# A change to a kernel

A Trainium2 kernel in Tile. Each change is traced through the code before it is run; then its result is given, and at the end why.

## The reference

~~~python
import jax, jax.numpy as jnp
from jax import lax
import numpy as np
D_MODEL = 1024
BATCH = 1
SEQ = 1024
DEPTH = 1
EPS = 1e-6
MLA_HEADS = 8
MLA_NOPE = 64
MLA_ROPE = 32
MLA_VDIM = 64
MLA_Q_RANK = 384
MLA_KV_RANK = 256
MLA_QK = MLA_NOPE + MLA_ROPE
MLA_WIDTH = MLA_HEADS * MLA_VDIM
ROPE_THETA = 10000.0
Q_BLOCK = 128
GLA_HEADS = 4
GLA_DK = D_MODEL // 2
GLA_DV = D_MODEL
GLA_HK = GLA_DK // GLA_HEADS
GLA_HV = GLA_DV // GLA_HEADS
GLA_GATE_RANK = 16
GLA_GATE_NORM = 16.0
GLA_CHUNK = 64
SPLITS = (MLA_Q_RANK, MLA_KV_RANK, MLA_ROPE, MLA_WIDTH,
          GLA_DK, GLA_DK, GLA_DV, GLA_GATE_RANK, GLA_DV,
          D_MODEL, D_MODEL)
D_IN = sum(SPLITS)
kernel_name = 'hybrid_mla_gla_block'
def rmsnorm(x, g):
    xf = x.astype(jnp.float32)
    y = xf * lax.rsqrt(jnp.mean(xf * xf, axis=-1, keepdims=True) + EPS)
    return (y * g.astype(jnp.float32)).astype(x.dtype)
def rope_tables(positions):
    half = MLA_ROPE // 2
    freqs = ROPE_THETA ** (-jnp.arange(half, dtype=jnp.float32) / half)
    ang = positions.astype(jnp.float32)[..., None] * freqs
    return jnp.cos(ang)[:, :, None, :], jnp.sin(ang)[:, :, None, :]
def apply_rope(x, cos, sin):
    half = MLA_ROPE // 2
    x1 = x[..., :half].astype(jnp.float32)
    x2 = x[..., half:].astype(jnp.float32)
    return jnp.concatenate([x1 * cos - x2 * sin, x2 * cos + x1 * sin], axis=-1).astype(x.dtype)
def mla_attention(q, k, v):
    B, S, H, _ = q.shape
    nb = S // Q_BLOCK
    scale = MLA_QK ** -0.5
    qb = q.reshape(B, nb, Q_BLOCK, H, MLA_QK).transpose(1, 0, 2, 3, 4)
    kpos = jnp.arange(S)
    def block(args):
        i, qi = args
        s = jnp.einsum('bqhd,bkhd->bhqk', qi, k, preferred_element_type=jnp.float32) * scale
        qpos = i * Q_BLOCK + jnp.arange(Q_BLOCK)
        s = jnp.where(kpos[None, :] <= qpos[:, None], s, -jnp.inf)
        p = jax.nn.softmax(s, axis=-1)
        return jnp.einsum('bhqk,bkhd->bqhd', p.astype(v.dtype), v)
    o = lax.map(block, (jnp.arange(nb), qb))
    return o.transpose(1, 0, 2, 3, 4).reshape(B, S, H, MLA_VDIM)
def gla_chunked(q, k, v, log_a):
    B, S, H, DK = q.shape
    DV = v.shape[-1]
    C = GLA_CHUNK
    N = S // C
    def chunks(t):
        return t.reshape(B, N, C, H, t.shape[-1]).transpose(1, 0, 3, 2, 4).astype(jnp.float32)
    qc = chunks(q) * (DK ** -0.5)
    kc, vc, gc = chunks(k), chunks(v), chunks(log_a)
    b = jnp.cumsum(gc, axis=3)
    b_last = b[:, :, :, -1:, :]
    q_in = qc * jnp.exp(b)
    k_in = kc * jnp.exp(-b)
    k_st = kc * jnp.exp(b_last - b)
    causal = jnp.tril(jnp.ones((C, C), jnp.float32))
    attn = jnp.einsum('nbhid,nbhjd->nbhij', q_in, k_in) * causal
    o_intra = jnp.einsum('nbhij,nbhjv->nbhiv', attn, vc)
    def step(state, inp):
        q_i, k_i, v_i, dec = inp
        o = jnp.einsum('bhid,bhdv->bhiv', q_i, state)
        state = dec[:, :, 0, :, None] * state + jnp.einsum('bhjd,bhjv->bhdv', k_i, v_i)
        return state, o
    s0 = jnp.zeros((B, H, DK, DV), jnp.float32)
    _, o_inter = lax.scan(step, s0, (q_in, k_st, vc, jnp.exp(b_last)))
    o = o_intra + o_inter
    return o.transpose(1, 0, 3, 2, 4).reshape(B, S, H, DV)
def setup_inputs(seed: int = 0) -> dict:
    key = jax.random.key(seed)
    ks = jax.random.split(key, 20)
    def w(k, shape, fan_in):
        return jax.random.normal(k, shape, jnp.float32) * fan_in ** -0.5
    def gain(k, shape):
        return 1.0 + 0.02 * jax.random.normal(k, shape, jnp.float32)
    x = jax.random.normal(ks[0], (BATCH, SEQ, D_MODEL), jnp.float32)
    positions = (jnp.arange(SEQ, dtype=jnp.int32)[None, :]
                 + jax.random.randint(ks[1], (BATCH, 1), 0, 64, dtype=jnp.int32))
    return {
        'x': x,
        'positions': positions,
        'g_in': gain(ks[2], (DEPTH, D_MODEL)),
        'w_in': w(ks[3], (DEPTH, D_MODEL, D_IN), D_MODEL),
        'g_q': gain(ks[4], (DEPTH, MLA_Q_RANK)),
        'w_uq': w(ks[5], (DEPTH, MLA_Q_RANK, MLA_HEADS * MLA_QK), MLA_Q_RANK),
        'g_kv': gain(ks[6], (DEPTH, MLA_KV_RANK)),
        'w_ukv': w(ks[7], (DEPTH, MLA_KV_RANK, MLA_HEADS * (MLA_NOPE + MLA_VDIM)), MLA_KV_RANK),
        'w_gla_gate': w(ks[8], (DEPTH, GLA_GATE_RANK, GLA_DK), GLA_GATE_RANK),
        'b_gla_gate': 0.01 * jax.random.normal(ks[9], (DEPTH, GLA_DK), jnp.float32),
        'g_gla': gain(ks[10], (DEPTH, GLA_HV)),
        'w_proj_mla': w(ks[11], (DEPTH, MLA_WIDTH, D_MODEL), MLA_WIDTH),
        'w_proj_gla': w(ks[12], (DEPTH, GLA_DV, D_MODEL), GLA_DV),
        'w_out': w(ks[13], (DEPTH, D_MODEL, D_MODEL), D_MODEL),
        'g_final': gain(ks[14], (D_MODEL,)),
    }
def reference(x, positions, g_in, w_in, g_q, w_uq, g_kv, w_ukv, w_gla_gate, b_gla_gate,
              g_gla, w_proj_mla, w_proj_gla, w_out, g_final):
    B, S, _ = x.shape
    cos, sin = rope_tables(positions)
    split_points = [int(p) for p in np.cumsum(SPLITS)[:-1]]
    for l in range(DEPTH):
        h = rmsnorm(x, g_in[l])
        proj = h @ w_in[l]
        (c_q, c_kv, k_r, z_mla, q_g, k_g, v_g, a_lr, z_gla,
         gate_mla, gate_gla) = jnp.split(proj, split_points, axis=-1)
        q = (rmsnorm(c_q, g_q[l]) @ w_uq[l]).reshape(B, S, MLA_HEADS, MLA_QK)
        q = jnp.concatenate([q[..., :MLA_NOPE], apply_rope(q[..., MLA_NOPE:], cos, sin)], axis=-1)
        kv = (rmsnorm(c_kv, g_kv[l]) @ w_ukv[l]).reshape(B, S, MLA_HEADS, MLA_NOPE + MLA_VDIM)
        k_nope, v_mla = kv[..., :MLA_NOPE], kv[..., MLA_NOPE:]
        k_rope = apply_rope(k_r[:, :, None, :], cos, sin)
        k = jnp.concatenate([k_nope, jnp.broadcast_to(k_rope, (B, S, MLA_HEADS, MLA_ROPE))], axis=-1)
        o_mla = mla_attention(q, k, v_mla).reshape(B, S, MLA_WIDTH)
        y_mla = (o_mla * jax.nn.silu(z_mla)) @ w_proj_mla[l]
        log_a = jax.nn.log_sigmoid((a_lr @ w_gla_gate[l] + b_gla_gate[l]).astype(jnp.float32)) / GLA_GATE_NORM
        o_gla = gla_chunked(q_g.reshape(B, S, GLA_HEADS, GLA_HK),
                            k_g.reshape(B, S, GLA_HEADS, GLA_HK),
                            v_g.reshape(B, S, GLA_HEADS, GLA_HV),
                            log_a.reshape(B, S, GLA_HEADS, GLA_HK))
        o_gla = rmsnorm(o_gla, g_gla[l]).astype(x.dtype).reshape(B, S, GLA_DV)
        y_gla = (o_gla * jax.nn.silu(z_gla)) @ w_proj_gla[l]
        merged = jax.nn.sigmoid(gate_mla) * y_mla + jax.nn.sigmoid(gate_gla) * y_gla
        x = x + merged @ w_out[l]
    return rmsnorm(x, g_final)
_drawn_inputs = setup_inputs
def setup_inputs(seed=0):
    import zlib
    import numpy as np
    out = dict(_drawn_inputs(seed))
    spreads = {}
    factors = {'g_in': 4.277,
     'g_q': 8.0,
     'g_kv': 8.0,
     'b_gla_gate': 37.368,
     'g_gla': 30.802,
     'g_final': 8.284}
    for name, (base, spread) in spreads.items():
        noise = np.random.default_rng([zlib.crc32(name.encode()), seed]).standard_normal(out[name].shape)
        drawn = base * np.exp(spread * noise) if base else spread * noise
        out[name] = __import__('jax').numpy.asarray(drawn.astype(out[name].dtype))
    for name, factor in factors.items():
        out[name] = (out[name] * factor).astype(out[name].dtype)
    return out
~~~

## The kernel

This version passes the check below. Parts that the changes do not touch are left out, as marked.

~~~python
from contextlib import ExitStack
import concourse.bass as bass
import concourse.tile as tile
from concourse import mybir
from concourse._compat import with_exitstack
F32 = mybir.dt.float32
F32R = mybir.dt.float32r
BF16 = mybir.dt.bfloat16
I32 = mybir.dt.int32
AF = mybir.ActivationFunctionType
ALU = mybir.AluOpType
PSUM = bass.MemoryType.PSUM
DRAM = bass.MemoryType.DRAM
P = 128
D = 1024
T = 1024
TH = 512
KT = 8
EPS = 1e-6
HEADS = 8
SCALE = 96 ** -0.5
DKS = 128 ** -0.5
NEG = -1e30
V_GIN, V_GQ, V_GKV, V_GGLA, V_B, V_FREQ, V_SGN = 0, 8, 11, 13, 15, 19, 20
NVEC = 22
U_MISC, U_Q, U_K, U_ZG, U_CQ, U_CKV, U_ZM, U_GM, U_GG = 0, 1, 5, 9, 17, 20, 22, 26, 34
NUNIT = 42
INV2PI = 0.15915494309189535
MAGIC = 12582912.0
# ... lines 30 to 32 left out
PI_CLAMP = 3.1415925
HALF_PI = 1.5707963267948966
@with_exitstack
def hybrid_mla_gla_block_kernel(ctx: ExitStack, tc: tile.TileContext, x, xt, pos, vec, gfin, wf, wv, wgate,
                                wuqr, wqk, wuv, wpm, wpg, wo, idn_d, msk_d, rst_d, onh_d, spread_d, out):
    nc = tc.nc
    R = lambda ap: ap.bitcast(F32)
    def pool(name, bufs=1, space=None, stack=ctx, **kw):
        if space is not None:
            kw["space"] = space
        kw["reuse_waits"] = "tile"
        return stack.enter_context(tc.tile_pool(name=name, bufs=bufs, **kw))
    def mk(pl, shape, dt, tag, bufs=None):
        kw = {} if bufs is None else {"bufs": bufs}
        return pl.tile(shape, dt, tag=tag, name=tag, **kw)
    cst = pool("cst")
    wrp = pool("wraw", 3)
    whp = pool("whi", 3)
    wlp = pool("wlo", 2)
    xgp = pool("xg")
    up = pool("u")
    dram = pool("spill", 1, DRAM)
    pj = pool("pj", 3, PSUM)
    state = {"n": 0}
    def load_w(src, shape, lo_engine=None):
        n = shape[0] * shape[1] if len(shape) == 2 else shape[0] * shape[1] * shape[2]
        def view(t):
            f = t[:, 0:n]
            if len(shape) == 2:
                return f.rearrange("p (a b) -> p a b", a=shape[0])
            return f.rearrange("p (a b c) -> p a b c", a=shape[0], b=shape[1])
        raw = mk(wrp, [P, 1024], F32, "wraw")
        nc.sync.dma_start(out=view(raw), in_=src)
        hi = mk(whp, [P, 1024], F32R, "whi")
        nc.scalar.copy(out=hi[:, 0:n], in_=raw[:, 0:n])
        lo = mk(wlp, [P, 1024], F32R, "wlo")
        eng = lo_engine or nc.vector
        eng.tensor_tensor(out=lo[:, 0:n], in0=raw[:, 0:n], in1=R(hi[:, 0:n]), op=ALU.subtract)
        return view(hi), view(lo)
    def mm3(ps, pairs):
        n = len(pairs)
        for i, ((ah, al), (bh, bl)) in enumerate(pairs):
            nc.tensor.matmul(out=ps, lhsT=ah, rhs=bh, start=(i == 0), stop=False)
            nc.tensor.matmul(out=ps, lhsT=ah, rhs=bl, start=False, stop=False)
        for i, ((ah, al), (bh, bl)) in enumerate(pairs):
            nc.tensor.matmul(out=ps, lhsT=al, rhs=bh, start=False, stop=(i == n - 1))
    def split(hi, lo, src, lo_engine=None):
        nc.scalar.copy(out=hi, in_=src)
        (lo_engine or nc.vector).tensor_tensor(out=lo, in0=src, in1=R(hi), op=ALU.subtract)
    vecs = mk(cst, [P, NVEC], F32, "vecs")
    nc.sync.dma_start(out=vecs, in_=vec)
    def vcol(base, i=0):
        return vecs[:, base + i:base + i + 1]
    def load_xg(h):
        xh = mk(xgp, [P, KT, TH], F32R, "xh")
        xl = mk(xgp, [P, KT, TH], F32R, "xl")
# ... lines 89 to 102 left out
    idr = mk(cst, [P, P], F32R, "idr")
# ... lines 104 to 107 left out
    nc.scalar.copy(out=wgs[0:96, :], in_=gates_raw[0:96, 0:512])
# ... lines 109 to 111 left out
    msk = mk(cst, [P, 3, P], F32, "msk")
# ... lines 113 to 115 left out
    onh = mk(cst, [P, 256], F32R, "onh")
    nc.vector.tensor_copy(out=onh, in_=onh_raw[:, 0:256])
    spr_raw = mk(wrp, [P, 1024], F32, "wraw")
    nc.sync.dma_start(out=spr_raw[0:16, 0:512], in_=spread_d)
    spr = mk(cst, [16, 4, P], F32R, "spr")
    nc.vector.tensor_copy(out=spr, in_=spr_raw[0:16, 0:512].rearrange("p (a b) -> p a b", a=4))
    onec = mk(cst, [P, 1], F32, "onec")
    nc.vector.memset(onec, 1.0)
    one2 = mk(cst, [P, 2], F32, "one2")
    nc.vector.memset(one2, 1.0)
    hpi = mk(cst, [P, 1], F32, "hpi")
    nc.vector.memset(hpi, HALF_PI)
    mhalf = mk(cst, [P, 8], F32, "mhalf")
    nc.vector.memset(mhalf, -0.5)
    ggh = mk(cst, [P, 2], F32, "ggh")
    nc.vector.tensor_scalar(out=ggh, in0=vecs[:, V_GGLA:V_GGLA + 2], scalar1=0.5, scalar2=None, op0=ALU.mult)
    junk = mk(cst, [P, D], BF16, "junk")
    gst = [mk(cst, [P, 256], F32, f"gst{g}") for g in range(4)]
    ugd = dram.tile([8, P, TH], F32, tag="ugd", name="ugd")
    gtd = dram.tile([16, P, TH], F32, tag="gtd", name="gtd")
    vsp = dram.tile([P, 4, HEADS, P], F32R, tag="vsp", name="vsp")
    ksp = dram.tile([HEADS, 64, 2, TH], F32R, tag="ksp", name="ksp")
    def rsqrt_cols(dst, ssq, inv_n):
        n = ssq.shape[-1]
        ms = mk(up, [P, n], F32, f"ms{n}", bufs=2)
        nc.vector.tensor_scalar(out=ms, in0=ssq, scalar1=inv_n, scalar2=EPS, op0=ALU.mult, op1=ALU.add)
        nc.gpsimd.tensor_tensor(out=dst, in0=ms, in1=mhalf[:, 0:n], op=ALU.pow)
    def bcast_row(cols, dst):
        ps = mk(pj, [P, TH], F32, "pj")
        for t in range(4):
            nc.tensor.matmul(out=ps[:, t * P:(t + 1) * P], lhsT=cols[:, t:t + 1].broadcast_to([P, P]), rhs=idn,
                             start=True, stop=True)
        nc.scalar.copy(out=dst, in_=ps)
    for h in range(2):
        ssq = mk(up, [P, 4], F32, "ssq")
        for t in range(4):
            xr = mk(wrp, [P, 1024], F32, "wraw")
            nc.sync.dma_start(out=xr, in_=x[h, t])
            nc.scalar.activation(junk, xr, AF.Square, accum_out=ssq[:, t:t + 1])
        rcol = mk(up, [P, 4], F32, "rcol")
        rsqrt_cols(rcol, ssq, 1.0 / D)
        rbc = mk(up, [P, TH], F32, "rbc")
        bcast_row(rcol, rbc)
        xh, xl = xg.pop(h) if h in xg else load_xg(h)
        def proj(w, nk=KT):
            wh, wl = w
            ps = mk(pj, [P, TH], F32, "pj")
            mm3(ps, [((wh[:, k, :], wl[:, k, :]), (xh[:, k, :], xl[:, k, :])) for k in range(nk)])
            return ps
        def silu2(ps, dst, tmp_pool):
            zr = mk(tmp_pool, [P, TH], F32, "zr")
            nc.vector.tensor_tensor(out=zr, in0=ps, in1=rbc, op=ALU.mult)
            th = mk(tmp_pool, [P, TH], F32, "th")
            nc.scalar.activation(th, zr, AF.Tanh, scale=0.5)
            nc.vector.scalar_tensor_tensor(out=dst, in0=th, scalar=onec, in1=zr, op0=ALU.add, op1=ALU.mult)
        def gate(i, tmp_pool):
            ps = proj(load_w(wf[U_GM + i], (8, 128)))
            zr = mk(tmp_pool, [P, TH], F32, "zr")
            nc.vector.tensor_tensor(out=zr, in0=ps, in1=rbc, op=ALU.mult)
            th = mk(tmp_pool, [P, TH], F32, "th")
            nc.scalar.activation(th, zr, AF.Tanh, scale=0.5)
            nc.sync.dma_start(out=gtd[i], in_=th)
        krr = mk(up, [P, TH], F32, "krr")
        with ExitStack() as gs:
# ... lines 180 to 189 left out
            S = []
# ... lines 191 to 204 left out
            for g in range(4):
# ... lines 206 to 274 left out
                oraw = mk(gp2, [P, 4, 256], F32, "oraw")
                oss = mk(gp2, [P, 4], F32, "oss")
                for cp in range(2):
                    ups = mk(gps, [P, 2, 256], F32, "ups")
                    ops = mk(gps, [P, 2, 256], F32, "ops", bufs=2)
                    for a in range(2):
                        c = 2 * cp + a
                        cs = slice(c * P, (c + 1) * P)
                        if not (h == 1 and c == 3):
                            mm3(ups[:, a, :], [((kth[:, cs], ktl[:, cs]), (vh[:, c, :], vl[:, c, :]))])
                        prs = [((ath[:, c, :], atl[:, c, :]), (vh[:, c, :], vl[:, c, :]))]
                        if sh is not None:
                            prs.append(((qh[:, cs], ql[:, cs]), (sh, sl)))
                        mm3(ops[:, a, :], prs)
                        nc.scalar.copy(out=oraw[:, c, :], in_=ops[:, a, :])
                        nc.scalar.activation(junk[:, 0:256], oraw[:, c, :], AF.Square, accum_out=oss[:, c:c + 1])
                        if h == 1 and c == 3:
                            continue
                        sm = mk(gp2, [P, 256], F32, "sm")
                        if st is None:
                            nc.vector.tensor_copy(out=sm, in_=ups[:, a, :])
                        else:
                            nc.vector.tensor_tensor(out=sm, in0=ups[:, a, :], in1=st, op=ALU.add)
                        if c == 3:
                            nc.vector.tensor_scalar(out=gst[g], in0=sm, scalar1=dec[:, 4:5], scalar2=None, op0=ALU.mult)
                        else:
                            st = mk(gp2, [P, 256], F32, "st")
                            nc.vector.tensor_scalar(out=st, in0=sm, scalar1=dec[:, c + 1:c + 2], scalar2=None,
                                                    op0=ALU.mult)
                            sh = mk(gp2, [P, 256], F32R, "sh")
# ... lines 305 to 324 left out
        um = mk(up, [P, 4, TH], F32, "um")
        with ExitStack() as as_:
# ... lines 327 to 346 left out
            nc.scalar.activation(cn, tn, AF.Sin, scale=-1.0, bias=hpi)
            def latent(u0, n, gbase, width, tag):
                raws = mk(pp, [P, 3, TH], F32, "craw")
                sq = mk(pp, [P, TH], F32, "csq")
# ... lines 351 to 373 left out
                hi = mk(ap, [P, n, TH], F32R, "chi" + tag)
                lo = mk(ap, [P, n, TH], F32R, "clo" + tag)
                for i in range(n):
                    nc.vector.scalar_tensor_tensor(out=raws[:, i, :], in0=raws[:, i, :], scalar=vcol(gbase, i), in1=fb,
                                                   op0=ALU.mult, op1=ALU.mult)
                    split(hi[:, i, :], lo[:, i, :], raws[:, i, :], nc.gpsimd)
                return hi, lo
            kvh, kvl = latent(U_CKV, 2, V_GKV, 256, "k")
            qqh, qql = latent(U_CQ, 3, V_GQ, 384, "q")
            def rotate(raw, rows):
                sw = mk(pp, [P, TH], F32, "sw")
                nc.vector.stream_shuffle(out=sw[rows], in_=raw[rows], mask=[(i + 16) % 32 for i in range(32)])
                nc.gpsimd.tensor_tensor(out=sw[rows], in0=sw[rows], in1=sn[rows], op=ALU.mult)
                nc.vector.tensor_tensor(out=raw[rows], in0=raw[rows], in1=cn[rows], op=ALU.mult)
                nc.vector.tensor_tensor(out=raw[rows], in0=raw[rows], in1=sw[rows], op=ALU.add)
            kb = [mk(ap, [P, 2, T], F32R, f"kb{i}") for i in range(2)]
            rotate(krr, slice(96, 128))
            krs = mk(pp, [P, 2, TH], F32R, "krs")
            split(krs[96:128, 0, :], krs[96:128, 1, :], krr[96:128])
            tks = slice(h * TH, (h + 1) * TH)
            for i in range(2):
                nc.scalar.copy(out=kb[i][64:96, :, tks], in_=R(krs[96:128]))
                if h == 1:
                    nc.gpsimd.dma_start(out=kb[i][64:96, :, 0:TH], in_=krsp)
                nc.vector.tensor_copy(out=kb[i][96:98, 0, 0:nk * P], in_=onec[96:98].broadcast_to([2, nk * P]))
            if h == 0:
                krsp = dram.tile([32, 2, TH], F32R, tag="krsp", name="krsp")
                nc.gpsimd.dma_start(out=krsp, in_=krs[96:128])
            w = load_w(wuqr, (2, 3, 128))
            qr = mk(ap, [P, 2, 2, TH], F32R, "qr")
            for j in range(2):
                ps = mk(pj, [P, TH], F32, "pj")
                mm3(ps, [((w[0][:, j, k, :], w[1][:, j, k, :]), (qqh[:, k, :], qql[:, k, :])) for k in range(3)])
                qrr = mk(pp, [P, TH], F32, "qrr")
                nc.scalar.copy(out=qrr, in_=ps)
                rotate(qrr, slice(0, P))
                split(qr[:, j, 0, :], qr[:, j, 1, :], qrr)
            vm = mk(ap, [P, 4, HEADS, P], F32R, "vm")
            w = load_w(wuv, (2, 512))
            for t in range(4):
                ts_ = slice(t * P, (t + 1) * P)
                ps = mk(pj, [P, TH], F32, "pj")
                mm3(ps, [((kvh[:, k, ts_], kvl[:, k, ts_]), (w[0][:, k, :], w[1][:, k, :])) for k in range(2)])
                pv = ps.rearrange("p (a b) -> p a b", a=HEADS)
                nc.scalar.copy(out=vm[:, t, :, 0:64], in_=pv)
                nc.vector.tensor_tensor(out=vm[:, t, :, 64:128], in0=pv, in1=R(vm[:, t, :, 0:64]), op=ALU.subtract)
            if h == 0:
                nc.gpsimd.dma_start(out=vsp, in_=vm)
            ps_.close()
            lp = pool("loop", 1, stack=as_)
            ap2 = pool("att2", 2, stack=as_)
            ap3 = pool("att3", 3, stack=as_)
            rs = mk(aps_, [P, TH], F32, "rs")
            for j in range(4):
                w = load_w(wqk[j], (5, 128))
                qps = mk(pj, [P, TH], F32, "pj")
                mm3(qps, [((w[0][:, k, :], w[1][:, k, :]), (qqh[:, k, :], qql[:, k, :])) for k in range(3)])
                kps = mk(pj, [P, TH], F32, "pj")
                mm3(kps, [((w[0][:, 3 + k, :], w[1][:, 3 + k, :]), (kvh[:, k, :], kvl[:, k, :])) for k in range(2)])
                if h == 1:
                    vo = mk(ap2, [P, 4, 2, P], F32R, "vo")
                    nc.gpsimd.dma_start(out=vo, in_=vsp[:, :, 2 * j:2 * j + 2, :])
                for e in range(2):
                    hd = 2 * j + e
                    es = slice(64 * e, 64 * e + 64)
                    kk = kb[e]
                    nc.scalar.copy(out=kk[0:64, 0, tks], in_=kps[es])
                    nc.vector.tensor_tensor(out=kk[0:64, 1, tks], in0=kps[es], in1=R(kk[0:64, 0, tks]), op=ALU.subtract)
                    if h == 0:
                        nc.gpsimd.dma_start(out=ksp[hd], in_=kk[0:64, :, 0:TH])
                    else:
                        nc.gpsimd.dma_start(out=kk[0:64, :, 0:TH], in_=ksp[hd])
                    qt = mk(ap2, [P, 2, TH], F32R, "qt")
                    nc.scalar.copy(out=qt[0:64, 0, :], in_=qps[es])
                    nc.vector.tensor_tensor(out=qt[0:64, 1, :], in0=qps[es], in1=R(qt[0:64, 0, :]), op=ALU.subtract)
                    rr = slice(32 * (hd % 4), 32 * (hd % 4) + 32)
                    nc.gpsimd.tensor_copy(out=qt[64:96], in_=R(qr[rr, hd // 4]))
                    mx = mk(ap2, [P, 4, 2], F32, "mx")
                    for t in range(4):
                        parts = []
                        if h == 1:
                            parts.append((0, TH))
                        parts.append((h * TH, (t + 1) * P))
                        for b, (k0, n) in enumerate(parts):
                            ps = mk(aps_, [P, TH], F32, "sc", bufs=3)
                            nc.tensor.matmul(out=ps[:, 0:n], lhsT=qt[0:96, 0, t * P:(t + 1) * P],
                                             rhs=kk[0:96, 0, k0:k0 + n], start=True, stop=True)
                            if b == len(parts) - 1:
                                nc.vector.tensor_tensor(out=ps[:, n - P:n], in0=ps[:, n - P:n], in1=msk[:, 1, :],
                                                        op=ALU.add)
                            nc.vector.reduce_max(mx[:, t, b:b + 1], ps[:, 0:n], axis=mybir.AxisListType.X)
                    if h == 1:
                        m1 = mk(ap2, [P, 4, 1], F32, "m1")
                        nc.vector.tensor_tensor(out=m1, in0=mx[:, :, 0:1], in1=mx[:, :, 1:2], op=ALU.max)
                    else:
                        m1 = mx[:, :, 0:1]
                    mt = mk(ap2, [P, 4, 2], F32R, "mt")
                    nc.vector.tensor_scalar(out=mt[:, :, 0:1], in0=m1, scalar1=-1.0, scalar2=None, op0=ALU.mult)
                    nc.vector.scalar_tensor_tensor(out=mt[:, :, 1:2], in0=m1, scalar=-1.0, in1=R(mt[:, :, 0:1]),
                                                   op0=ALU.mult, op1=ALU.subtract)
                    ps = mk(aps_, [P, TH], F32, "sc", bufs=3)
                    for t in range(4):
                        nc.tensor.matmul(out=ps[0:2, t * P:(t + 1) * P], lhsT=mt[:, t, :], rhs=idr, start=True, stop=True)
                    nc.scalar.copy(out=qt[96:98, 0, :], in_=ps[0:2])
                    ov = mk(aps_, [P, TH], F32, "ov")
                    acc = mk(ap2, [P, TH], F32, "acc")
                    for kt in range(nk):
                        q0 = max(kt - 4 * h, 0) * P
                        n = TH - q0
                        ks = slice(kt * P, (kt + 1) * P)
                        ps = mk(aps_, [P, TH], F32, "sc", bufs=3)
                        nc.tensor.matmul(out=ps[:, 0:n], lhsT=kk[0:98, 0, ks], rhs=qt[0:98, 0, q0:TH], start=True, stop=False)
                        nc.tensor.matmul(out=ps[:, 0:n], lhsT=kk[0:96, 0, ks], rhs=qt[0:96, 1, q0:TH], start=False, stop=False)
                        nc.tensor.matmul(out=ps[:, 0:n], lhsT=kk[0:96, 1, ks], rhs=qt[0:96, 0, q0:TH], start=False, stop=True)
                        if kt >= 4 * h:
                            nc.vector.tensor_tensor(out=ps[:, 0:P], in0=ps[:, 0:P], in1=msk[:, 2, :], op=ALU.add)
                        p = acc if kt == 0 else mk(ap3, [P, TH], F32, "p")
                        nc.scalar.activation(p[:, 0:n], ps[:, 0:n], AF.Exp, scale=SCALE)
                        ph = mk(ap3, [P, TH], F32R, "ph")
                        pl = mk(ap3, [P, TH], F32R, "pl")
                        nc.scalar.copy(out=ph[:, 0:n], in_=p[:, 0:n])
                        nc.vector.tensor_tensor(out=pl[:, 0:n], in0=p[:, 0:n], in1=R(ph[:, 0:n]), op=ALU.subtract)
                        if kt > 0:
                            nc.gpsimd.tensor_tensor(out=acc[:, q0:TH], in0=acc[:, q0:TH], in1=p[:, 0:n], op=ALU.add)
                        vv = vm[:, kt - 4 * h, hd, :] if kt >= 4 * h else vo[:, kt, e, :]
                        nc.tensor.matmul(out=ov[:, q0:TH], lhsT=vv, rhs=ph[:, 0:n], start=(kt == 0), stop=False)
                        nc.tensor.matmul(out=ov[:, q0:TH], lhsT=vv, rhs=pl[:, 0:n], start=False, stop=(kt == nk - 1))
                    ah = mk(lp, [P, 2, TH], F32R, "ah")
                    split(ah[:, 0, :], ah[:, 1, :], acc)
                    oh = onh[:, 126 - 2 * hd:254 - 2 * hd]
                    nc.tensor.matmul(out=rs, lhsT=oh, rhs=ah[:, 0, :], start=(hd == 0), stop=False)
                    nc.tensor.matmul(out=rs, lhsT=oh, rhs=ah[:, 1, :], start=False, stop=(hd == 7))
                    ot = mk(lp, [64, TH], F32, "ot")
                    nc.scalar.copy(out=ot, in_=ov[64:128])
                    nc.vector.tensor_tensor(out=um[es, j, :], in0=ov[0:64], in1=ot, op=ALU.add)
                    gate(2 * hd, lp)
                    gate(2 * hd + 1, lp)
                zps = proj(load_w(wf[U_ZM + j], (8, 128)))
                sz = mk(lp, [P, TH], F32, "sz")
                silu2(zps, sz, lp)
                nc.gpsimd.tensor_tensor(out=um[:, j, :], in0=um[:, j, :], in1=sz, op=ALU.mult)
            ri = mk(lp, [64, TH], F32, "ot")[0:16]
            nc.vector.reciprocal(out=ri, in_=rs[0:16])
            rih = mk(lp, [P, 2, TH], F32R, "ah")[0:16]
            split(rih[:, 0, :], rih[:, 1, :], ri)
            for j in range(4):
                ps = mk(pj, [P, TH], F32, "pj")
                nc.tensor.matmul(out=ps, lhsT=spr[:, j, :], rhs=rih[:, 0, :], start=True, stop=False)
                nc.tensor.matmul(out=ps, lhsT=spr[:, j, :], rhs=rih[:, 1, :], start=False, stop=True)
                nc.vector.tensor_tensor(out=um[:, j, :], in0=um[:, j, :], in1=ps, op=ALU.mult)
        with ExitStack() as fs:
            fp = pool("fin", 1, stack=fs)
            fp2 = pool("fin2", 2, stack=fs)
            fps = pool("finps", 5, PSUM, stack=fs)
            gh = mk(fp, [P, 8, TH], F32R, "gh")
            gl = mk(fp, [P, 8, TH], F32R, "gl")
            mhh = mk(fp, [P, 4, TH], F32R, "mhh")
# ... lines 531 to 562 left out
            for n in range(2):
                ns = slice(n * TH, (n + 1) * TH)
                ps = [mk(fps, [P, TH], F32, "y") for _ in range(4)]
                for kp in range(4):
                    w = load_w(wo[n, kp], (2, 512))
                    for t in range(4):
                        ts_ = slice(t * P, (t + 1) * P)
                        for i in range(2):
                            k = 2 * kp + i
                            nc.tensor.matmul(out=ps[t], lhsT=zh[:, k, ts_], rhs=w[0][:, i, :], start=(k == 0), stop=False)
                            nc.tensor.matmul(out=ps[t], lhsT=zh[:, k, ts_], rhs=w[1][:, i, :], start=False, stop=False)
                            nc.tensor.matmul(out=ps[t], lhsT=zl[:, k, ts_], rhs=w[0][:, i, :], start=False, stop=(k == 7))
                for t in range(4):
                    nc.vector.scalar_tensor_tensor(out=xo[t][:, ns], in0=ps[t], scalar=0.5, in1=xo[t][:, ns],
                                                   op0=ALU.mult, op1=ALU.add)
            for t in range(4):
                fsq = mk(fp2, [P, 1], F32, "fsq")
                nc.scalar.activation(junk, xo[t], AF.Square, accum_out=fsq)
                fr = mk(fp2, [P, 1], F32, "fr")
                rsqrt_cols(fr, fsq, 1.0 / D)
                nc.vector.scalar_tensor_tensor(out=xo[t], in0=xo[t], scalar=fr, in1=gf, op0=ALU.mult, op1=ALU.mult)
                nc.sync.dma_start(out=out[h, t], in_=xo[t])
_OUTS = [((1, T, D), "float32")]
_FREQ = [1.0, 0.5623413324356079, 0.3162277638912201, 0.17782793939113617, 0.10000000149011612, 0.05623413249850273,
# ... lines 587 to 589 left out
def _layout(x, positions, g_in, w_in, g_q, w_uq, g_kv, w_ukv, w_gla_gate, b_gla_gate, g_gla, w_proj_mla, w_proj_gla,
# ... lines 591 to 596 left out
    w = w_in[0]
    def tiles(m, nk):
        return m.reshape(nk, 128, -1, 128).transpose(2, 1, 0, 3)
    misc = np.zeros((D, 128), w.dtype)
# ... lines 601 to 603 left out
    wf = np.concatenate([tiles(misc, 8), tiles(w[:, 1184:1696], 8), tiles(w[:, 1696:2208], 8), tiles(w[:, 3248:4272], 8),
                         tiles(w[:, 0:384], 8), tiles(w[:, 384:640], 8), tiles(w[:, 672:1184], 8),
                         tiles(w[:, 4272:5296], 8), tiles(w[:, 5296:6320], 8)])
# ... lines 607 to 626 left out
    vec[:, V_FREQ] = np.tile(np.array(_FREQ, f), 8)
# ... lines 628 to 630 left out
    msk = np.zeros((128, 3, 128), f)
# ... lines 632 to 636 left out
    onh = np.zeros((128, 256), f)
# ... lines 638 to 645 left out
def _build(arrays):
    import concourse.bacc as _bacc
    nc = _bacc.Bacc("TRN2", target_bir_lowering=False, num_devices=1)
    args = []
    for n, a in enumerate(arrays):
        args.append(nc.dram_tensor(f"in_{n}_dram", a.shape, mybir.dt.from_np(a.dtype), kind="ExternalInput").ap())
    o = nc.dram_tensor("out_0_dram", (1, T, D), F32, kind="ExternalOutput").ap()
    args.append(o.rearrange("o (h t p) d -> (o h) t p d", h=2, t=4))
    with tile.TileContext(nc, schedule_with_timeline_sim=True) as tc:
        hybrid_mla_gla_block_kernel(tc, *args)
    return nc
def kernel(**inputs):
    from concourse.bass_utils import run_bass_kernel_spmd as _run
    arrays = _layout(**inputs)
    nc = _build(arrays)
    r = _run(nc, [{f"in_{n}_dram": a for n, a in enumerate(arrays)}], core_ids=[0])
    return r.results[0]["out_0_dram"]
~~~

## The check

Each version is built for the chip and then run in the instruction-level simulator with its race detector on. The run must end, and the outputs must be finite and agree with the reference within bounds. A version can fail by a data race, a semaphore race, a deadlock, NaN or inf, wrong values, a read of memory that it has not written, or a refusal by the build. The simulator fills memory that was never written with NaN and refuses most reads of bytes that still belong to an earlier tile. Tile gives a tile its slot at its first write; tiles of one tag take their slots in the order in which the code first writes them, while other ready work may be reordered; a deadlock over slots is found when the kernel is built.

## Change 1, to the kernel above

~~~diff
--- before.py
+++ after.py
@@ -16,6 +16,8 @@
 T = 1024
 TH = 512
 KT = 8
+NPJ = 2
+NSC = 4
 EPS = 1e-6
 HEADS = 8
 SCALE = 96 ** -0.5
@@ -52,7 +54,7 @@
     xgp = pool("xg")
     up = pool("u")
     dram = pool("spill", 1, DRAM)
-    pj = pool("pj", 3, PSUM)
+    pj = pool("pj", NPJ, PSUM)
     state = {"n": 0}
     def load_w(src, shape, lo_engine=None):
         n = shape[0] * shape[1] if len(shape) == 2 else shape[0] * shape[1] * shape[2]
@@ -424,12 +426,14 @@
             ap2 = pool("att2", 2, stack=as_)
             ap3 = pool("att3", 3, stack=as_)
             rs = mk(aps_, [P, TH], F32, "rs")
-            for j in range(4):
+            ctxs = {}
+            def head_inputs(j):
                 w = load_w(wqk[j], (5, 128))
                 qps = mk(pj, [P, TH], F32, "pj")
                 mm3(qps, [((w[0][:, k, :], w[1][:, k, :]), (qqh[:, k, :], qql[:, k, :])) for k in range(3)])
                 kps = mk(pj, [P, TH], F32, "pj")
                 mm3(kps, [((w[0][:, 3 + k, :], w[1][:, 3 + k, :]), (kvh[:, k, :], kvl[:, k, :])) for k in range(2)])
+                vo = None
                 if h == 1:
                     vo = mk(ap2, [P, 4, 2, P], F32R, "vo")
                     nc.gpsimd.dma_start(out=vo, in_=vsp[:, :, 2 * j:2 * j + 2, :])
@@ -447,71 +451,88 @@
                     nc.scalar.copy(out=qt[0:64, 0, :], in_=qps[es])
                     nc.vector.tensor_tensor(out=qt[0:64, 1, :], in0=qps[es], in1=R(qt[0:64, 0, :]), op=ALU.subtract)
                     rr = slice(32 * (hd % 4), 32 * (hd % 4) + 32)
-                    nc.gpsimd.tensor_copy(out=qt[64:96], in_=R(qr[rr, hd // 4]))
-                    mx = mk(ap2, [P, 4, 2], F32, "mx")
-                    for t in range(4):
-                        parts = []
-                        if h == 1:
-                            parts.append((0, TH))
-                        parts.append((h * TH, (t + 1) * P))
-                        for b, (k0, n) in enumerate(parts):
-                            ps = mk(aps_, [P, TH], F32, "sc", bufs=3)
-                            nc.tensor.matmul(out=ps[:, 0:n], lhsT=qt[0:96, 0, t * P:(t + 1) * P],
-                                             rhs=kk[0:96, 0, k0:k0 + n], start=True, stop=True)
-                            if b == len(parts) - 1:
-                                nc.vector.tensor_tensor(out=ps[:, n - P:n], in0=ps[:, n - P:n], in1=msk[:, 1, :],
-                                                        op=ALU.add)
-                            nc.vector.reduce_max(mx[:, t, b:b + 1], ps[:, 0:n], axis=mybir.AxisListType.X)
+                    nc.scalar.copy(out=qt[64:96], in_=R(qr[rr, hd // 4]))
+                    ctxs[hd] = (kk, qt, vo)
+            def row_max(hd):
+                kk, qt, vo = ctxs[hd]
+                mx = mk(ap2, [P, 4, 2], F32, "mx")
+                for t in range(4):
+                    parts = []
                     if h == 1:
-                        m1 = mk(ap2, [P, 4, 1], F32, "m1")
-                        nc.vector.tensor_tensor(out=m1, in0=mx[:, :, 0:1], in1=mx[:, :, 1:2], op=ALU.max)
-                    else:
-                        m1 = mx[:, :, 0:1]
-                    mt = mk(ap2, [P, 4, 2], F32R, "mt")
-                    nc.vector.tensor_scalar(out=mt[:, :, 0:1], in0=m1, scalar1=-1.0, scalar2=None, op0=ALU.mult)
-                    nc.vector.scalar_tensor_tensor(out=mt[:, :, 1:2], in0=m1, scalar=-1.0, in1=R(mt[:, :, 0:1]),
-                                                   op0=ALU.mult, op1=ALU.subtract)
-                    ps = mk(aps_, [P, TH], F32, "sc", bufs=3)
-                    for t in range(4):
-                        nc.tensor.matmul(out=ps[0:2, t * P:(t + 1) * P], lhsT=mt[:, t, :], rhs=idr, start=True, stop=True)
-                    nc.scalar.copy(out=qt[96:98, 0, :], in_=ps[0:2])
-                    ov = mk(aps_, [P, TH], F32, "ov")
-                    acc = mk(ap2, [P, TH], F32, "acc")
-                    for kt in range(nk):
-                        q0 = max(kt - 4 * h, 0) * P
-                        n = TH - q0
-                        ks = slice(kt * P, (kt + 1) * P)
-                        ps = mk(aps_, [P, TH], F32, "sc", bufs=3)
-                        nc.tensor.matmul(out=ps[:, 0:n], lhsT=kk[0:98, 0, ks], rhs=qt[0:98, 0, q0:TH], start=True, stop=False)
-                        nc.tensor.matmul(out=ps[:, 0:n], lhsT=kk[0:96, 0, ks], rhs=qt[0:96, 1, q0:TH], start=False, stop=False)
-                        nc.tensor.matmul(out=ps[:, 0:n], lhsT=kk[0:96, 1, ks], rhs=qt[0:96, 0, q0:TH], start=False, stop=True)
-                        if kt >= 4 * h:
-                            nc.vector.tensor_tensor(out=ps[:, 0:P], in0=ps[:, 0:P], in1=msk[:, 2, :], op=ALU.add)
-                        p = acc if kt == 0 else mk(ap3, [P, TH], F32, "p")
-                        nc.scalar.activation(p[:, 0:n], ps[:, 0:n], AF.Exp, scale=SCALE)
-                        ph = mk(ap3, [P, TH], F32R, "ph")
-                        pl = mk(ap3, [P, TH], F32R, "pl")
-                        nc.scalar.copy(out=ph[:, 0:n], in_=p[:, 0:n])
-                        nc.vector.tensor_tensor(out=pl[:, 0:n], in0=p[:, 0:n], in1=R(ph[:, 0:n]), op=ALU.subtract)
-                        if kt > 0:
-                            nc.gpsimd.tensor_tensor(out=acc[:, q0:TH], in0=acc[:, q0:TH], in1=p[:, 0:n], op=ALU.add)
-                        vv = vm[:, kt - 4 * h, hd, :] if kt >= 4 * h else vo[:, kt, e, :]
-                        nc.tensor.matmul(out=ov[:, q0:TH], lhsT=vv, rhs=ph[:, 0:n], start=(kt == 0), stop=False)
-                        nc.tensor.matmul(out=ov[:, q0:TH], lhsT=vv, rhs=pl[:, 0:n], start=False, stop=(kt == nk - 1))
-                    ah = mk(lp, [P, 2, TH], F32R, "ah")
-                    split(ah[:, 0, :], ah[:, 1, :], acc)
-                    oh = onh[:, 126 - 2 * hd:254 - 2 * hd]
-                    nc.tensor.matmul(out=rs, lhsT=oh, rhs=ah[:, 0, :], start=(hd == 0), stop=False)
-                    nc.tensor.matmul(out=rs, lhsT=oh, rhs=ah[:, 1, :], start=False, stop=(hd == 7))
-                    ot = mk(lp, [64, TH], F32, "ot")
-                    nc.scalar.copy(out=ot, in_=ov[64:128])
-                    nc.vector.tensor_tensor(out=um[es, j, :], in0=ov[0:64], in1=ot, op=ALU.add)
-                    gate(2 * hd, lp)
-                    gate(2 * hd + 1, lp)
-                zps = proj(load_w(wf[U_ZM + j], (8, 128)))
-                sz = mk(lp, [P, TH], F32, "sz")
-                silu2(zps, sz, lp)
-                nc.gpsimd.tensor_tensor(out=um[:, j, :], in0=um[:, j, :], in1=sz, op=ALU.mult)
+                        parts.append((0, TH))
+                    parts.append((h * TH, (t + 1) * P))
+                    for b, (k0, n) in enumerate(parts):
+                        ps = mk(aps_, [P, TH], F32, "sc", bufs=NSC)
+                        nc.tensor.matmul(out=ps[:, 0:n], lhsT=qt[0:96, 0, t * P:(t + 1) * P],
+                                         rhs=kk[0:96, 0, k0:k0 + n], start=True, stop=True)
+                        if b == len(parts) - 1:
+                            nc.vector.tensor_tensor(out=ps[:, n - P:n], in0=ps[:, n - P:n], in1=msk[:, 1, :],
+                                                    op=ALU.add)
+                        nc.vector.reduce_max(mx[:, t, b:b + 1], ps[:, 0:n], axis=mybir.AxisListType.X)
+                if h == 1:
+                    m1 = mk(ap2, [P, 4, 1], F32, "m1")
+                    nc.vector.tensor_tensor(out=m1, in0=mx[:, :, 0:1], in1=mx[:, :, 1:2], op=ALU.max)
+                else:
+                    m1 = mx[:, :, 0:1]
+                mt = mk(ap2, [P, 4, 2], F32R, "mt")
+                nc.vector.tensor_scalar(out=mt[:, :, 0:1], in0=m1, scalar1=-1.0, scalar2=None, op0=ALU.mult)
+                nc.vector.scalar_tensor_tensor(out=mt[:, :, 1:2], in0=m1, scalar=-1.0, in1=R(mt[:, :, 0:1]),
+                                               op0=ALU.mult, op1=ALU.subtract)
+                ps = mk(aps_, [P, TH], F32, "sc", bufs=NSC)
+                for t in range(4):
+                    nc.tensor.matmul(out=ps[0:2, t * P:(t + 1) * P], lhsT=mt[:, t, :], rhs=idr, start=True, stop=True)
+                nc.scalar.copy(out=qt[96:98, 0, :], in_=ps[0:2])
+            def weighted(hd):
+                kk, qt, vo = ctxs[hd]
+                j, e = hd // 2, hd % 2
+                es = slice(64 * e, 64 * e + 64)
+                ov = mk(aps_, [P, TH], F32, "ov")
+                acc = mk(ap2, [P, TH], F32, "acc")
+                for kt in range(nk):
+                    q0 = max(kt - 4 * h, 0) * P
+                    n = TH - q0
+                    ks = slice(kt * P, (kt + 1) * P)
+                    ps = mk(aps_, [P, TH], F32, "sc", bufs=NSC)
+                    nc.tensor.matmul(out=ps[:, 0:n], lhsT=kk[0:98, 0, ks], rhs=qt[0:98, 0, q0:TH], start=True, stop=False)
+                    nc.tensor.matmul(out=ps[:, 0:n], lhsT=kk[0:96, 0, ks], rhs=qt[0:96, 1, q0:TH], start=False, stop=False)
+                    nc.tensor.matmul(out=ps[:, 0:n], lhsT=kk[0:96, 1, ks], rhs=qt[0:96, 0, q0:TH], start=False, stop=True)
+                    if kt >= 4 * h:
+                        nc.vector.tensor_tensor(out=ps[:, 0:P], in0=ps[:, 0:P], in1=msk[:, 2, :], op=ALU.add)
+                    p = acc if kt == 0 else mk(ap3, [P, TH], F32, "p")
+                    nc.scalar.activation(p[:, 0:n], ps[:, 0:n], AF.Exp, scale=SCALE)
+                    ph = mk(ap3, [P, TH], F32R, "ph")
+                    pl = mk(ap3, [P, TH], F32R, "pl")
+                    nc.scalar.copy(out=ph[:, 0:n], in_=p[:, 0:n])
+                    nc.vector.tensor_tensor(out=pl[:, 0:n], in0=p[:, 0:n], in1=R(ph[:, 0:n]), op=ALU.subtract)
+                    if kt > 0:
+                        nc.gpsimd.tensor_tensor(out=acc[:, q0:TH], in0=acc[:, q0:TH], in1=p[:, 0:n], op=ALU.add)
+                    vv = vm[:, kt - 4 * h, hd, :] if kt >= 4 * h else vo[:, kt, e, :]
+                    nc.tensor.matmul(out=ov[:, q0:TH], lhsT=vv, rhs=ph[:, 0:n], start=(kt == 0), stop=False)
+                    nc.tensor.matmul(out=ov[:, q0:TH], lhsT=vv, rhs=pl[:, 0:n], start=False, stop=(kt == nk - 1))
+                ah = mk(lp, [P, 2, TH], F32R, "ah")
+                split(ah[:, 0, :], ah[:, 1, :], acc)
+                oh = onh[:, 126 - 2 * hd:254 - 2 * hd]
+                nc.tensor.matmul(out=rs, lhsT=oh, rhs=ah[:, 0, :], start=(hd == 0), stop=False)
+                nc.tensor.matmul(out=rs, lhsT=oh, rhs=ah[:, 1, :], start=False, stop=(hd == 7))
+                ot = mk(lp, [64, TH], F32, "ot")
+                nc.scalar.copy(out=ot, in_=ov[64:128])
+                nc.vector.tensor_tensor(out=um[es, j, :], in0=ov[0:64], in1=ot, op=ALU.add)
+            head_inputs(0)
+            row_max(0)
+            for hd in range(HEADS):
+                if hd + 1 < HEADS:
+                    if hd % 2 == 1:
+                        head_inputs(hd // 2 + 1)
+                    row_max(hd + 1)
+                weighted(hd)
+                gate(2 * hd, lp)
+                gate(2 * hd + 1, lp)
+                if hd % 2 == 1:
+                    j = hd // 2
+                    zps = proj(load_w(wf[U_ZM + j], (8, 128)))
+                    sz = mk(lp, [P, TH], F32, "sz")
+                    silu2(zps, sz, lp)
+                    nc.gpsimd.tensor_tensor(out=um[:, j, :], in0=um[:, j, :], in1=sz, op=ALU.mult)
             ri = mk(lp, [64, TH], F32, "ot")[0:16]
             nc.vector.reciprocal(out=ri, in_=rs[0:16])
             rih = mk(lp, [P, 2, TH], F32R, "ah")[0:16]
~~~

### Trace

1. The diff, in order.
 - Constants `NPJ = 2`, `NSC = 4`.
 - `pj = pool("pj", NPJ, PSUM)`: the projection pool goes from 3 banks to 2.
 - The j loop's head becomes `head_inputs(j)`. It touches tags `wraw`/`whi`/`wlo`, `pj`, `vo`, `qt`, the tiles `kb[0]`/`kb[1]`, and DRAM `ksp`/`vsp`.
 - `qt[64:96]` is now filled by ScalarE instead of GpSimd. `ctxs[hd] = (kk, qt, vo)` is recorded.
 - `row_max(hd)` holds tags `mx`, `m1`, `mt`, `sc` and rows 96:98 of `qt`.
 - `weighted(hd)` holds `ov`, `acc`, `sc`, `p`, `ph`, `pl`, `ah`, `rs`, `ot`, `um`.
 - A new driver runs inputs and row maximum one head ahead of the weighted sum.

2. PSUM size. Each [P, 512] F32 tile is 2048 bytes, one bank. In the attention loop: pj 2, `sc` 4, `ov` 1, `rs` 1, making 8 of 8. The earlier split was 3 + 3 + 1 + 1, also 8. The final stage has 5 + 2 = 7. The printed part fits; other tags of `aps_`, if any, are in lines left out, but the total there is unchanged.

3. Two pj slots. `head_inputs` holds `qps` and `kps` together, which is 2. `gate`, `proj`, the qrr loop and the spread loop hold one at a time. The left-out GLA and `latent` lines cannot be counted. Nothing printed needs three.

4. `nc.scalar.copy(out=qt[64:96], in_=R(qr[rr, hd // 4]))`. For hd = 5, `rr` is 32:64 and the output is 64:96: 32 partitions each, starting on quadrant boundaries, with shape [32, 2, 512] on both sides. Source and destination are SBUF, which ScalarE reads and writes. The output is F32R, as for the other scalar copies into `qt`. Legal, and the values are the same.

5. Driver order by hand.
 - Before the loop: inputs(0) writes qt0, qt1, kb[0] = K0, kb[1] = K1; then max(0).
 - hd = 0: max(1), weighted(0), gates 0 and 1.
 - hd = 1: inputs(1), max(2), weighted(1), gates 2 and 3, silu for j = 0.
 - hd = 2: max(3), weighted(2).
 - hd = 3: inputs(2), max(4), weighted(3).
 - hd = 5: inputs(3), max(6), weighted(5).
 - hd = 7: no inputs, weighted(7), silu for j = 3.
 So inputs(j+1) comes before the weighted sum of the odd head 2j+1.

6. Do the `qt` slots deadlock? `qt` has two. At hd = 1, qt2 takes qt0's slot once weighted(0) is over. qt3 needs qt1's slot, and qt1 is read by weighted(1), which is later in the code. Does weighted(1) need qt3? Its `sc` tiles follow those of max(2), which read qt2 and kb[0], not qt3. `ov` waits for weighted(0)'s reads. `acc`, `ph`, `pl` and `p` do not touch qt3.
 `qps` stays in its pj slot until qt3 is written, but the next pj tile is that of gate(2), which the code puts after weighted(1), and weighted(1) takes no pj tile. The first write of qt3 therefore waits while other ready work goes ahead. The graph has no cycle, provided ScalarE and VectorE work of weighted(1) is placed ahead of the stalled copy, which the stated reordering permits.

7. `vo` has two slots: vo1 is written beside vo0, and vo2 comes at hd = 3 after the last reader of vo0, weighted(1). `mx` and `mt` are finished within each `row_max`. `ctxs` keeps the right `vo` object. This closes.

8. Does `kk` survive until its weighted sum? It is no rotating tile: `kk = kb[e]`, and `kb` holds two tiles made once per h, indexed by the parity of the head. At hd = 1, inputs(1) reaches e = 1, hd = 3 and executes `nc.scalar.copy(out=kk[0:64, 0, tks], in_=kps[es])` and the residual subtraction into `kk[0:64, 1, tks]`, both into kb[1]. Then weighted(1) unpacks the same kb[1] from `ctxs[1]` and runs `lhsT=kk[0:98, 0, ks]`. Tile orders accesses by code order, so K3 is written after max(1)'s reads and before weighted(1)'s reads. No race arises; head 1's queries meet head 3's keys deterministically. For h = 1, the DMA `kk[0:64, :, 0:TH]` from `ksp[3]` replaces the older half too.
 Heads 3 and 5 suffer the same with K5 and K7. Even heads are safe: kb[0] gets K2 after weighted(0). Head 7 is safe, nothing being loaded after it.

9. Does this add a cycle to step 6? The kb[1] write waits for max(1) and `kps`, and `kps` is produced without qt3. weighted(1) waits for the kb[1] write. qt3 waits for weighted(1). Still acyclic.

10. Are the values finite? Rows 96:98 of qt1 carry minus the row maximum of q1·K1, while weighted(1) exponentiates SCALE·(q1·K3 − max(q1·K1)). The shift no longer bounds the exponent. Sizes: `g_q` and `g_kv` are multiplied by 8, and the up-projections have std fan_in^-0.5, so q and k_nope elements have std about 8. A 64-term dot has std about 8·8·8 = 512, and times 96^-0.5 = 0.102 about 52. The rope part is common to both heads.

11. Row 0, h = 0 sees a single key. Its exponent is the difference of two independent values of std 52, hence std about 73, where it should be 0. Above about 88.7, fp32 `Exp` overflows: about one chance in nine. Then `ph` is inf, and `pl` = inf − inf is NaN. Far enough below zero, all of the row underflows, `acc` is 0, `rs` is 0, `nc.vector.reciprocal` gives inf, and `split` makes inf − inf. Either sign is fatal; together about one in five per head for row 0.

12. Later rows: over n keys both maxima tighten, but at row 1 the difference still has std about 61, at row 3 about 51, at row 15 about 38. Summed over early rows, both signs and heads 1, 3, 5, several such events are expected. One is enough: a NaN in `rs` via `ah` also spreads across heads, since the one-hot and spread matmuls multiply it by zeros in the same token column. It reaches `um` and the output.

13. Remaining places. `rs` keeps start at hd 0 and stop at hd 7, in ascending order. Between them no other group writes that bank. Every `um[es, j, :]` is written before the silu multiply of its j. Gates cover 0 to 15. All fine.

14. Weighing. The overwrite of kb[1] before weighted(1), weighted(3) and weighted(5) is certain on every schedule. Its plain effect is wrong attention for three heads; with scores this wide and a stale maximum, overflow or zero sums should turn it into inf and NaN. If by luck no row crosses the range, finite wrong values remain. A build deadlock over `qt` is possible only if the scheduler cannot go past the stalled copy. The forecast is non-finite numbers.

Verdict before the run: it produces NaN or inf (chance of passing: 2 in 100).

### Result

The version produced NaN or inf.

~~~text
NonfiniteError: dt.float32@sc_2565_set:[[512, 128], [1, 512]]_acted has 3 nonfinite elements, 0.00457763671875%
~~~

## Trying a fix

Step 8 found it, steps 10 and 11 the overflow: 3 of the 65,536 `Exp` results (`_acted`) from a [128, 512] `sc` tile are nonfinite, about 0.0046 percent. K3, K5 and K7 must enter `kb[1]` after `weighted` of the previous odd head; moving that extraction keeps the lookahead.

~~~diff
--- before.py
+++ after.py
@@ -438,5 +438,5 @@
                     vo = mk(ap2, [P, 4, 2, P], F32R, "vo")
                     nc.gpsimd.dma_start(out=vo, in_=vsp[:, :, 2 * j:2 * j + 2, :])
-                for e in range(2):
+                def extract(e):
                     hd = 2 * j + e
                     es = slice(64 * e, 64 * e + 64)
@@ -454,4 +454,6 @@
                     nc.scalar.copy(out=qt[64:96], in_=R(qr[rr, hd // 4]))
                     ctxs[hd] = (kk, qt, vo)
+                extract(0)
+                return extract
             def row_max(hd):
                 kk, qt, vo = ctxs[hd]
@@ -518,12 +520,14 @@
                 nc.scalar.copy(out=ot, in_=ov[64:128])
                 nc.vector.tensor_tensor(out=um[es, j, :], in0=ov[0:64], in1=ot, op=ALU.add)
-            head_inputs(0)
+            head_inputs(0)(1)
             row_max(0)
             for hd in range(HEADS):
                 if hd + 1 < HEADS:
                     if hd % 2 == 1:
-                        head_inputs(hd // 2 + 1)
+                        extract_next = head_inputs(hd // 2 + 1)
                     row_max(hd + 1)
                 weighted(hd)
+                if hd % 2 == 1 and hd + 1 < HEADS:
+                    extract_next(1)
                 gate(2 * hd, lp)
                 gate(2 * hd + 1, lp)
~~~

Each odd head's keys now enter `kb[1]` after the last reader of the previous odd head and before their own `row_max`, which comes an iteration later. No tile is added. `qps` and `kps` fill both `pj` slots through `weighted`, which takes none, and are read out before the gates ask for one; `qt` likewise has a free slot in code order. The remaining risk is a fault that the nonfinite stop hid, which looks small. Chance of passing: 92 in 100.

The patched version passed the check.

The run confirms that the order of the odd heads' keys was the fault and that both `pj` slots suffice; the patched version was not run on a chip. The patch cures it. "Each odd head's keys" has a predecessor only from head 3 on, and "must" holds for two fixed tiles: a third key tile would do, if there is room. Given up: the second head's extraction ahead of the previous odd head's `weighted`; `row_max` stays ahead.

## Why change 1 failed

The rule comes from the code: what a named buffer holds must stay there until its last reader has run. Tile orders accesses in code order, so it keeps this overwrite faithfully and no race is reported. In the first kernel each head was consumed before the next write of its parity. A chip would be harmed: the same order gives it the wrong keys (not run).

The trace in hindsight. The forecast was right. Steps 8, 10 and 11 decide the case and hold; the std of 512, the scaled 52 and the difference of about 73 were recounted. Step 12's spreads are estimates, and its "about 38" for row 15 comes nearer 40. Its claim that NaN spreads through zeros of the one-hot and spread matrices, and step 11's zero-sum path through `rs`, rest on left-out contents, and the failing run did not need them: the reported elements arise before any reciprocal. Since that run reached an activation, the build doubt over `qt` in steps 6 and 14 is settled. The patched version passed with the one-head lookahead of `row_max` kept.

To carry over. When a loop is pipelined so that an iteration's inputs are written ahead, list every buffer chosen by fixed index and not by pool rotation, and check that each write to it comes, in code order, after the last read of the value it replaces; Tile's ordering will not object to an early overwrite.
